# A change to a kernel

A Trainium2 kernel in raw Bass. Each change is traced through the code before it is run; then its result is given, and at the end why.

## The inputs

From the reference program:

~~~python
D_MODEL = 1024
BATCH = 1
SEQ = 256
DEPTH = 2
HEAD_DIM = 64
ATTN_SCALE = HEAD_DIM ** -0.5
ROPE_THETA = 10000.0
Q_BLOCK = 128
NEG_INF = -1e30
NORM_EPS = 1e-6
A_HEADS = D_MODEL // (4 * HEAD_DIM)
A_KV_HEADS = max(1, A_HEADS // 2)
A_WINDOW = 128
B_HEADS = D_MODEL // (4 * HEAD_DIM)
B_KV_HEADS = 1
CMP_STRIDE = 16
CMP_LEN = 2 * CMP_STRIDE
CMP_HIDDEN = 4 * HEAD_DIM
SLC_LEN = 64
SLC_TOPK = 16
NSA_WINDOW = 512
SLC_FORCED_SCORE = 1e9
C_HEAD_DIM = 128
C_HEADS = D_MODEL // (2 * C_HEAD_DIM)
CONV_WIDTH = 4
GDN_CHUNK = 64
D_FF_RAW = -(-8 * D_MODEL // 3)
D_FF = -(-D_FF_RAW // 256) * 256
A_Q = A_HEADS * HEAD_DIM
A_KV = A_KV_HEADS * HEAD_DIM
B_Q = B_HEADS * HEAD_DIM
B_KV = B_KV_HEADS * HEAD_DIM
B_GATES = 3 * B_HEADS
C_QK = C_HEADS * C_HEAD_DIM
MIX_WIDTH = A_Q + B_Q + C_QK
IN_SPLITS = (A_Q, A_KV, A_KV, B_Q, B_KV, B_KV, B_KV, B_KV, B_KV, B_KV, B_GATES, 3 * C_QK, C_QK, C_HEADS, C_HEADS)
IN_WIDTH = sum(IN_SPLITS)
N_HEADS = 16
A_HEADS_2 = 8
def setup_inputs(seed=0):
    out = dict(first_inputs(seed))
    for name, value in second_inputs(seed + 1).items():
        if name != "x":
            out[name + "_2"] = value
    return out
def setup_inputs(seed=0):
    import zlib
    import numpy as np
    out = dict(_drawn_inputs(seed))
    spreads = {}
    factors = {'attn_sinks': 5.828,
     'cmp_pe_k': 8.0,
     'cmp_pe_v': 3.861,
     'idx_k_norm_2': 3.211,
     'ffn_norm_2': 2.752,
     'conv_b_2': 2.769,
     'final_norm_2': 2.835}
    for name, (base, spread) in spreads.items():
        noise = np.random.default_rng([zlib.crc32(name.encode()), seed]).standard_normal(out[name].shape)
        drawn = base * np.exp(spread * noise) if base else spread * noise
        out[name] = jnp.asarray(drawn.astype(out[name].dtype))
    for name, factor in factors.items():
        out[name] = (out[name] * factor).astype(out[name].dtype)
    return out
~~~

## The kernel

This version passes the check below. Parts that the changes do not touch are left out, as marked.

~~~python
import concourse.bass as bass
from concourse import mybir
from contextlib import ExitStack
F32 = mybir.dt.float32
F32R = mybir.dt.float32r
ALU = mybir.AluOpType
ACT = mybir.ActivationFunctionType
AX = mybir.AxisListType
P = 128
S = 256
QT = S // P
D = 1024
KT = D // P
# ... lines 14 to 18 left out
CH = 512
HALF = KT * CH // 2
# ... lines 21 to 23 left out
ADA_FIRST = 2 * D // CH
SLOTS = 3
# ... lines 26 to 29 left out
N_CMP = S // 16 - 1
# ... lines 31 to 35 left out
NORM_AHEAD = 3
DEPTH = 3
LEVELS = 7
# ... lines 39 to 41 left out
MOD_COL = 256
# ... lines 43 to 65 left out
def hybrid_then_mixture(nc, xT, c, vec1, vec2, consts, dist, table, ada, w_mix, w_tok, w_cmp, w_out, w_gu, w_dn,
                        even_in, even_tail, odd_in, w_o2, w_up2, w_dn2, y, bias_dram,
                        bias_wide):
    phases = {}
    halves = []
    count = dict(chunk=0, event=0, tile=0)
    chunk_end = []
    ada_at = []
# ... lines 74 to 76 left out
        ph = phases[name] = dict(n0=count["chunk"], e0=count["event"], t0=count["tile"], u0=len(halves), chunks=len(kinds),
                                 at=[], kinds=kinds, tile_event=[])
        for j, kind in enumerate(kinds):
# ... lines 80 to 121 left out
    phase("down0", DOWN, FT * P // 2)
    phase("odd", ["columns", "tokens"] + ["columns"] * 3 + ["tokens"])
    phase("o1", OUT)
# ... lines 125 to 130 stand in the diff
    late = [u for l in range(L1) for u in range(phases[f"out{l}"]["u0"], phases[f"out{l}"]["u0"] + AHEAD)]
    norm_input = [None, "out0", "dn0", "out1", "dn1", None, "o0", "down0", "o1", "down1"]
    in_place = 4
# ... lines 134 to 142 left out
    with ctx:
# ... lines 144 to 148 left out
        ring = sb("ring", [P, SLOTS, KT * CH])
# ... lines 150 to 163 left out
        mod = sb("mod", [P, L1, 48])
        gain = sb("gain", [P, L1, 2, KT])
# ... lines 166 to 185 left out
        h_lo = split_part("h_lo", "h", 0, KT, S)
        mix_lo = split_part("mix_lo", "mix", 0, KT, S)
        hi_T = split_part("hi_T", "lg", 0, KT, S)
# ... lines 189 to 247 left out
        acc = view(18432, 2, CH)
# ... lines 249 to 263 left out
        bank = ctx.enter_context(nc.psum_tensor("bank", [P, 8, 512], F32))
# ... lines 265 to 268 left out
        def vec(l, name):
            at, n = V1[name]
            return v1[:, l, at:at + n]
# ... lines 272 to 284 left out
        first_in = sem("first_in")
        consts_in = sem("consts_in")
        half_in_first = sem("half_in_first")
        first_hi_ready = [sem(f"first_hi_ready{u}") for u in range(2)]
        first_lo_ready = [sem(f"first_lo_ready{u}") for u in range(2)]
# ... lines 290 to 292 left out
        slot_in = [sem(f"slot_in{s}") for s in range(SLOTS)]
        gemm_ready = sem("gemm_ready")
# ... lines 295 to 308 left out
        acc_ready = sem("acc_ready")
        rows_ready = sem("rows_ready")
        mod_ready = sem("mod_ready")
        late_in = [sem(f"late_in{half}") for half in range(2)]
        mod_read = sem("mod_read")
# ... lines 314 to 319 left out
        std_ready = sem("std_ready")
        hn_ready = sem("hn_ready")
        h_hi_ready = sem("h_hi_ready")
# ... lines 323 to 328 left out
        h_ready = sem("h_ready")
# ... lines 330 to 395 left out
        dve_chain = sem("dve_chain")
# ... lines 397 to 410 left out
        def hybrid_units(l):
# ... lines 412 to 422 left out
            def both(v):
# ... lines 424 to 445 left out
        def biased_units(q0, k0, v0, groups, bset, g0, sel, step=2):
# ... lines 447 to 478 left out
        def _(sp):
            sp.dma_start(c_in[:, :], c).then_inc(c_loaded, 16)
            def load(n, src, size):
                if n >= SLOTS:
                    kind, value = chunk_end[n - SLOTS]
                    sp.wait_ge(gemm_ready if kind == "event" else rows_ready, value)
                sp.dma_start(ring[:, n % SLOTS, 0:size], src).then_inc(slot_in[n % SLOTS], 16)
            def load_phase(name, src, per_chunk, size):
                ph = phases[name]
                n0, e0, chunks = ph["n0"], ph["e0"], ph["chunks"]
# ... lines 489 to 491 left out
                if turns > 1:
                    with sp.Fori(0, turns) as i:
                        for j in range(SLOTS):
                            sp.wait_ge(gemm_ready, i * (SLOTS * per_chunk) + e0 + per_chunk * (j + 1))
                            sp.dma_start(ring[:, (n0 + j) % SLOTS, 0:size].rearrange("p (a n) -> p a n", a=1),
                                         src[bass.ds(i * SLOTS + SLOTS + j, 1)].rearrange("a p n -> p a n"))\
                                .then_inc(slot_in[(n0 + j) % SLOTS], 16)
                    done = SLOTS * (turns + 1)
                else:
                    done = min(SLOTS, chunks)
                for j in range(done, chunks):
                    load(n0 + j, src[j], size)
            full = KT * CH
            def load_ada(m):
                load(ada_at[m], ada[m], full)
            for l in range(L1):
                if l == 0:
# ... lines 509 to 528 stand in the diff
                        for dst, src in ((cn[:, CN_FIRST:CNW], consts[:, CN_FIRST:CNW]),
                                         (v1[:, :, V1_FIRST:V1W], vec1[:, :, V1_FIRST:V1W])):
                            sp.dma_start(dst, src).then_inc(consts_in, 16)
                load(phases[f"tok{l}"]["n0"], w_tok[l], KT * TOKW)
                for j, at in enumerate(phases[f"in{l}"]["at"]):
                    size = KT * CMP_AT if j == 1 else full
                    load(at, w_mix[l][3 + j][:, 0:size], size)
# ... lines 536 to 539 left out
                if l == 0:
                    sp.dma_start(v2[:, :, :], vec2).then_inc(vec2_in, 16)
                    sp.wait_ge(tab_out, 16)
# ... lines 543 to 549 left out
            sp.wait_ge(wide_out, 16)
            sp.wait_ge(gemm_freed, phases["first"]["t0"])
            sp.dma_start(bias2[:, 0, :, :], skewed(0)).then_inc(bias_in, 16)
# ... lines 553 to 566 left out
        def _(pe):
            def chunk_in(n):
                pe.wait_ge(slot_in[n % SLOTS], 16 * (n // SLOTS + 1))
# ... lines 570 to 577 left out
            def split_half(u, cols):
                n, at, size, _ = halves[u]
                hi = hi_part(u, size).rearrange("p (k n) -> p k n", n=cols)
                lo = w_lo[:, n % SLOTS, at:at + size].rearrange("p (k n) -> p k n", n=cols)
                return hi, lo
            def half_in(u):
                pe.wait_ge(w_lo_ready, u + 1)
            def three(out, w_parts, x_parts, start, stop):
                (wh, wl), (xh, xl) = w_parts, x_parts
                nc.tensor.matmul(out, wh, xh, start=start, stop=False)
                nc.tensor.matmul(out, wh, xl, start=False, stop=False)
                return nc.tensor.matmul(out, wl, xh, start=False, stop=stop)
            def channel_tile(out, w, col, src, k0=0, ks=KT, width=P):
                (wh, wl), (xh, xl) = w, src
                for k in range(ks):
                    last = three(out, (wh[:, k, col:col + width], wl[:, k, col:col + width]),
                                 (xh[:, k0 + k, :], xl[:, k0 + k, :]), k0 + k == 0, k0 + k == KT - 1)
                return last
            def normalised(first):
                def wait(k):
                    pe.wait_ge(h_ready, first + k + 1)
                return wait
# ... lines 600 to 607 stand in the diff
                        last = three(bank[:, m, 0:S], (wh[:, k, cs], wl[:, k, cs]), (xh[:, k, :], xl[:, k, :]),
# ... lines 609 to 614 stand in the diff
                for k in range(ks):
                    last = three(out, (xh[:, k0 + k, qs], xl[:, k0 + k, qs]), (wh[:, k, lo:hi], wl[:, k, lo:hi]),
                                 k0 + k == 0, k0 + k == KT - 1)
                return last
# ... lines 619 to 628 stand in the diff
                        tile_free(name, 0)
                        first_tiles(w, src, ready)
                        continue
                    for m in range(cols // P):
# ... lines 633 to 644 stand in the diff
            def tokens_chunk(name, nn, j, first_bank=0, parts=(0, 1), between=None):
                for part in parts:
                    u = phases[name]["u0"] + 2 * nn + part
                    half_in(u)
                    w = split_half(u, CH // 2)
                    for qt in range(QT):
# ... lines 651 to 654 left out
                        if part == 1 or qt == QT - 1:
                            last.then_inc(gemm_ready, 1)
                        if between and qt == 0:
                            between()
            def norm_sums(n):
                for k in range(KT):
                    if n in added:
                        if 0 < k < KT - 2:
                            continue
                        if k == 0:
                            pe.wait_ge(sq_added, added.index(n) + 1)
# ... lines 666 to 672 left out
            def stream_on(count, src=cn[:, 0:CH]):
                for _ in range(count):
                    nc.tensor.matmul(bank[:, 6, :], const("ones"), src, start=True, stop=True)
            def ada_dots(m, to, i, count):
                chunk_in(ada_at[m])
                w = ring[:, ada_at[m] % SLOTS, :].rearrange("p (k n) -> p k n", k=KT)
                one_column = slice(COLS - 1 - i, 2 * COLS - 1 - i)
                for k in range(KT):
                    rows = slice(COLS * (k % 4), COLS * (k % 4) + COLS)
                    last = nc.tensor.matmul(bank[rows, to, :], c_wide[:, k, one_column], w[:, k, :],
# ... lines 683 to 693 stand in the diff
                pe.wait_ge(acc_ready, m + 1)
                for t in range(4):
                    rows = slice(COLS * t, COLS * t + COLS)
                    last = nc.tensor.matmul(bank[rows, to, 0:P], one_row[:, COLS - 1 - i:2 * COLS - 1 - i],
                                            late_sums[:, m % 2, t * P:t * P + P], start=i == 0, stop=i == count - 1,
                                            tile_position=(0, COLS * t))
                last.then_inc(mod_ready, 1)
            def turn_late(group):
                pe.wait_ge(late_copied, group + 1)
                nc.tensor.transpose(bank[:, 7, LATE_COL:LATE_COL + P], acc[:, 0, 0:P], ident).then_inc(late_turned, 1)
# ... lines 704 to 714 left out
                    last = nc.tensor.matmul(bank[:, U["bank"] + s // 2, (s % 2) * S:(s % 2) * S + U["w"]],
                                            U["q"][s], U["k"][s], start=True, stop=True)
# ... lines 717 to 728 left out
            def values(u):
                U = units[u]
                pe.wait_ge(pt_ready, u + 1)
                if U["start"] and evacs_before(u):
                    pe.wait_ge(o_evac, evacs_before(u))
                tiles = key_tiles(u)
                for heads in U["pv"]:
                    for kt, n in tiles:
                        for lo, hi, rows, col, v in heads:
                            last = nc.tensor.matmul(
                                bank[rows, 6, col * P:(col + hi - lo) * P], v(kt), pT[0:n, u % 2, kt, lo * P:hi * P],
                                start=U["start"] and kt == 0, stop=U["end"] and kt == tiles[-1][0])
                last.then_inc(pv_done, 1)
# ... lines 742 to 762 left out
            def log_decays(l):
# ... lines 764 to 766 left out
                for ch in range(NCH):
                    last = nc.tensor.matmul(bank[:, 4 + ch // 4, (ch % 4) * P:(ch % 4) * P + P], gB[:, ch, :], upper,
                                            start=True, stop=True)
# ... lines 770 to 776 stand in the diff
                    pe.wait_ge(consts_in, 16 * 2)
                token_major(l, 0)
                columns_chunk(conv_name, 2, 8, src, parts=(1,))
                for qt in range(QT):
                    tile_free(f"tok{l}", qt)
                for part in range(2):
                    u = phases[f"tok{l}"]["u0"] + part
                    half_in(u)
                    for qt in range(QT):
                        last = token_tile(bank[:, qt, 0:TOKW], split_half(u, TOKW), 0, TOKW, src, qt,
                                          KT // 2 * part, KT // 2)
                        if part == 1 or qt == QT - 1:
                            last.then_inc(gemm_ready, 1)
# ... lines 790 to 967 left out
            def out_half(l, half, k0, k1):
                ph = phases[f"out{l}"]
                half_in(ph["u0"] + half)
                wh, wl = split_half(ph["u0"] + half, CH // 2)
                for m in range(2):
                    cs = slice(m * P, m * P + P)
# ... lines 974 to 978 left out
            def unsplit_chunk(name, n):
                ph = phases[name]
                done = KT * wide.index(name) + min(wide.index(name) + 1, L1)
# ... lines 982 to 985 left out
                for k in range(KT):
                    pe.wait_ge(unscaled_ready, done + k + 1)
                    for t in (2, 3, 0, 1):
                        if k == 0 and t == 1:
                            pe.wait_ge(gemm_freed, ph["t0"])
                        cs = slice(t % 2 * P, t % 2 * P + P)
# ... lines 992 to 1028 left out
            def down(name, done):
                ph = phases[name]
                def part_sum(j, part):
                    u = ph["u0"] + (j + 2 * part if j < 2 else 2 * j + part)
                    half_in(u)
                    wh, wl = split_half(u, P)
                    both, right = bank[:, 4 + j % 3, :], bank[:, 4 + j % 3, S:2 * S]
# ... lines 1036 to 1043 left out
                    last.then_inc(gemm_ready, 1)
                def next_modulation(j):
                    if name == "dn0" and j in NEXT_ADA:
                        if j == NEXT_ADA[0]:
                            pe.wait_ge(mod_read, 2)
# ... lines 1049 to 1052 left out
                pe.wait_ge(hidden_ready, done - 5)
# ... lines 1054 to 1056 left out
                pe.wait_ge(hidden_ready, done)
# ... lines 1058 to 1065 left out
                        if name == "dn0" and j == KT - 1 and part == 0:
                            turn_late(1)
            pe.wait_ge(tables_in, 16 * 2)
            for a in range(2):
# ... lines 1070 to 1086 stand in the diff
                    pe.wait_ge(mod_read, 4)
                    norm_sums(n)
                    stream_on(4)
                pe.wait_ge(tab_copied, 2)
                m = ADA_L * l + ADA_FIRST
# ... lines 1092 to 1096 left out
            def woven_halves(t0, h0):
                def taken(tiles):
                    pe.wait_ge(gemm_freed, t0 + tiles)
                def columns_half(i, j):
                    half_in(h0 + i)
                    w = split_half(h0 + i, CH // 2)
                    for m in range(2):
                        taken(max(j + m - 2, 0))
                        channel_tile(bank[:, WOVEN[(j + m) % 3], 0:S], w, m * P, (hi_T, h_lo)).then_inc(gemm_ready, 1)
                def tokens_half(i, j, part):
                    half_in(h0 + i)
                    w = split_half(h0 + i, CH // 2)
                    for qt in range(QT):
# ... lines 1110 to 1113 left out
                        if part == 1 or qt == QT - 1:
                            last.then_inc(gemm_ready, 1)
                return taken, columns_half, tokens_half
            def out_part(l, half, k0, k1, tiles=(0, 1)):
                out = phases[f"o{l}"]
                half_in(out["u0"] + half)
                wh, wl = split_half(out["u0"] + half, CH // 2)
                for m in tiles:
# ... lines 1122 to 1124 left out
                    cs = slice(m * P, m * P + P)
# ... lines 1126 to 1178 left out
                nc.tensor.matmul(bank[:, 6, 0:S], const("halves"), tmp[:, 0, :], start=True, stop=True)\
# ... lines 1180 to 1330 left out
        def _(act):
            ch = Chain(act, act_chain)
            def norm_squares(n, scale=None, shift=None):
# ... lines 1334 to 1338 left out
                for j in range(4):
# ... lines 1340 to 1355 left out
                    if scale is not None:
                        if j == 0 and shift is not None:
                            nc.scalar.activation(unscaled[:, :, S], shift, ACT.Copy).then_inc(unscaled_ready, 1)
# ... lines 1359 to 1361 left out
                act.wait_ge(ssq_ready, own_gap.index(n) + 1)
                nc.scalar.activation(std[:, :], bank[:, 7, 0:S], ACT.Sqrt, bias=const("eps"), scale=1.0 / D)\
                    .then_inc(std_ready, 1)
                if scale is not None:
                    unscaled_tiles(3)
                elif ph:
# ... lines 1368 to 1375 stand in the diff
                    else:
                        ins = nc.scalar.activation(hi_T[:, k, :], h[:, k, :], ACT.Identity, bias=shift[:, k:k + 1])
                    ins.then_inc(h_hi_ready, 1)
            def high(u, turn=None, late_now=False):
                if u >= len(halves) or u in unsplit or ((u in late or u in own_home) and not late_now):
                    return
                n, at, size, _ = halves[u]
                slot, arrived = n % SLOTS, 16 * (n // SLOTS + 1)
                if at == 0:
                    act.wait_ge(slot_in[slot], arrived if turn is None else turn * 16 + arrived)
                if u in own_home:
                    act.wait_ge(scores_ready, stages[own_home[u]][0] + 4)
                elif u >= AHEAD:
                    used = halves[u - AHEAD * (2 if u - AHEAD in unsplit else 1)][3]
                    act.wait_ge(gemm_ready, used if turn is None else turn * (4 * SLOTS) + used)
                nc.scalar.activation(hi_part(u, size), ring[:, slot, at:at + size], ACT.Copy)\
# ... lines 1392 to 1411 stand in the diff
                nc.scalar.activation(dst, src, func).then_inc(gemm_freed, 1)
            def exps(u):
                U, b = units[u], units[u]["b"]
# ... lines 1415 to 1428 left out
            def take_conv(l, t):
                act.wait_ge(gemm_ready, phases[f"conv{l}"]["tile_event"][t])
                nc.scalar.activation(conv_in[:, t, 3:3 + S], bank[:, t % 4, 0:S], ACT.Copy)
                nc.scalar.activation(conv[:, t, :], bank[:, t % 4, 0:S], ACT.Copy,
                                     scale=vec(l, "conv")[:, 36 + t:37 + t]).then_inc(gemm_freed, 1)
            def four(ap):
                return ap.rearrange("p (a n) -> p a n", a=4)
            def rows_of(l, part):
                for cc in range(2):
# ... lines 1438 to 1446 left out
                    else:
                        for i in range(GH):
                            at = 160 + GH * cc + i
                            last = nc.scalar.activation(vb[:, GH * cc + i, :], bank[:, b, i * P:i * P + P], ACT.Copy,
                                                        scale=small[:, at:at + 1])
# ... lines 1452 to 1504 left out
            def mixing(l):
# ... lines 1506 to 1564 left out
                for cc in range(2):
# ... lines 1566 to 1572 left out
                    nc.scalar.activation(small[:, at], small[:, 144 + GH * cc:148 + GH * cc], ACT.Sqrt,
                                         bias=const("eps"), scale=1.0 / GD).then_inc(o_std, 1)
                    if cc == 0:
                        act.wait_ge(o_evac, evacs_before(stages[f"hybrid{l}"][1]))
                        nc.scalar.activation(hi_T[:, 2:4, :], mix[:, 2:4, :], ACT.Copy).then_inc(mix_hi_ready, 1)
# ... lines 1578 to 1586 left out
            def late_rows(m, at):
                act.wait_ge(mod_ready, m + 1)
                nc.scalar.activation(acc[:, 0, 0:P], bank[:, at, 0:P], ACT.Copy).then_inc(late_copied, 1)
# ... lines 1590 to 1595 left out
            nc.scalar.activation(c_silu[:, :], c_in[:, :], ACT.Silu).then_inc(c_ready, 1)
            act.wait_ge(tab_ready, 1)
            for a in range(2):
# ... lines 1599 to 1607 stand in the diff
                if l:
                    norm_squares(n)
                if l == 0:
# ... lines 1611 to 1617 stand in the diff
                input_columns(l)
                mixing(l)
                norm_squares(n + 1, gain[:, l, 1, :], mod[:, l, 24:32])
                norm_high(n + 1, mod[:, l, 24:32])
                ph = phases[f"gu{l}"]
                def gate_chunk(j, turn=None):
                    step = 0 if turn is None else turn * (4 * SLOTS)
# ... lines 1625 to 1628 left out
                    for b in range(2):
# ... lines 1630 to 1634 left out
                        act.wait_ge(gemm_ready, step + ph["e0"] + 4 * j + 2 * b + 1)
                        act.wait_ge(gemm_freed, step + ph["t0"] + 4 * j + 2 * b - 2)
                        nc.scalar.activation(sg[:, b, :], bank[:, 2 * b, 0:S], ACT.Silu).then_inc(sg_ready, 1)
                        high(ph["u0"] + 2 * j + b + AHEAD, turn)
                    act.wait_ge(gemm_freed, step + ph["t0"] + 4 * j + 4)
# ... lines 1640 to 1649 left out
            def squares_and_high(l, n):
                u0 = phases[late_norms[l]]["u0"]
                for k in range(KT):
# ... lines 1653 to 1660 left out
                    if l == 0:
                        nc.scalar.activation(late_squares[:, at, S:2 * S], x[:, k, :], ACT.Square,
                                             scale=const("final1")[:, k:k + 1])
# ... lines 1664 to 1799 left out
            for l, woven_layer in enumerate((even_layer, odd_layer)):
# ... lines 1801 to 1807 left out
                def value_chunk(j, turn=None):
                    step = 0 if turn is None else turn * (4 * SLOTS)
# ... lines 1810 to 1845 left out
        def _(dve):
            V = nc.vector
            ch = Chain(dve, dve_chain)
            def rms(n):
                dve.wait_ge(std_ready, own_gap.index(n) + 1)
                ch(V.reciprocal(rstd[:, :], std[:, :]))
            def normalise_tile(k, scale, out, sig):
                V.scalar_tensor_tensor(out=out[:, k, :], in0=x[:, k, :], scalar=scale[:, k:k + 1], in1=rstd[:, :],
                                       op0=ALU.mult, op1=ALU.mult).then_inc(sig, 1)
            def normalise_into(n, scale, out, sig):
                rms(n)
                for k in range(KT):
                    normalise_tile(k, scale, out, sig)
            def normalise(n, scale, shift=None):
# ... lines 1860 to 1874 stand in the diff
                    else:
                        ins = V.scalar_tensor_tensor(out=h_lo[:, k, :], in0=h[:, k, :], scalar=shift[:, k:k + 1],
                                                     in1=hi_T[:, k, :].bitcast(F32), op0=ALU.add, op1=ALU.subtract)
                    ins.then_inc(h_ready, 1)
                    if k + NORM_AHEAD < KT:
                        normalise_tile(k + NORM_AHEAD, scale, h, hn_ready)
                if norm_input[n] and not before:
                    low(phases[norm_input[n]]["u1"] - 1 + AHEAD)
            def low(u, turn=None, late_now=False):
# ... lines 1884 to 1888 left out
                V.tensor_tensor(w_lo[:, n % SLOTS, at], ring[:, n % SLOTS, at], hi_part(u, size).bitcast(F32),
                                ALU.subtract).then_inc(w_lo_ready, 3 if u + 1 in unsplit else 1)
            def scale_tiles(name):
                ph = phases[name]
                dve.wait_ge(gemm_ready, ph["e0"] + 4)
# ... lines 1894 to 1898 left out
            def first_low(u, piece):
                slot, at = halves[u][0] % SLOTS, piece * HALF // 2
                of = slice(u * HALF + at, u * HALF + at + HALF // 2)
                if piece:
                    dve.wait_ge(w_hi_ready, u + 1)
                else:
                    dve.wait_ge(first_hi_ready[u], 1)
                V.tensor_tensor(w_lo[:, slot, of], ring[:, slot, of], w_hi[:, u, at:at + HALF // 2].bitcast(F32), ALU.subtract)\
                    .then_inc(w_lo_ready if piece else first_lo_ready[u], 1)
# ... lines 1908 to 2014 left out
            def rope(l, t):
# ... lines 2016 to 2019 left out
                V.tensor_tensor(rot[:, t, :], tmp[:, 0, :], tmp[:, 1, :], ALU.add).then_inc(rope_done, 1)
# ... lines 2021 to 2032 left out
            def convolution(l, part):
                cw = vec(l, "conv").rearrange("p (j t) -> p j t", j=4)
                dve.wait_ge(gemm_freed, phases[f"conv{l}"]["t0"] + 4 * part + 4)
                for tap in range(3):
                    if tap:
                        ch.wait()
                    for t in range(4 * part, 4 * part + 4):
                        ins = V.scalar_tensor_tensor(out=conv[:, t, :], in0=conv_in[:, t, tap:tap + S],
                                                     scalar=cw[:, tap, t:t + 1], in1=conv[:, t, :],
                                                     op0=ALU.mult, op1=ALU.add)
# ... lines 2043 to 2045 left out
                            ch.mark(ins)
            def input_columns(l):
                u0 = phases[f"conv{l}"]["u0"]
# ... lines 2049 to 2057 stand in the diff
                convolution(l, 1)
                lows(7, 9)
                convolution(l, 2)
                lows(9, 10)
# ... lines 2062 to 2064 left out
                V.tensor_scalar(ga, ga, 1.0, None, ALU.add).then_inc(g_arg, 1)
# ... lines 2066 to 2083 left out
            def mixing(l):
# ... lines 2085 to 2116 left out
                def update(lv):
                    done = l * 2 * (LEVELS - 1) + 2 * (lv - 1)
# ... lines 2119 to 2177 left out
                for cc in range(2):
                    cs = slice(cc * P, cc * P + P)
# ... lines 2180 to 2229 left out
            def residual(name, gate, late=None):
# ... lines 2231 to 2235 left out
                for k in range(KT):
# ... lines 2237 to 2253 left out
                    if late:
                        l, n, gain = late
# ... lines 2256 to 2263 left out
                    if norm_input.index(name) in added and k in (4, 6):
                        dve.wait_ge(sq_ready, sq_before[norm_input.index(name)] + k // 2)
                        ch(V.tensor_tensor(h[:, 0:2, :], h[:, 0:2, :], h[:, k - 2:k, :], ALU.add))
                        if k == 6:
                            V.tensor_tensor(h[:, 0, :], h[:, 0, :], h[:, 1, :], ALU.add).then_inc(sq_added, 1)
# ... lines 2269 to 2282 left out
            def modulation(l, m0, m1):
                at = MOD_COL + 4 * ADA_L * l
                ch(V.tensor_tensor(mod[:, l, 4 * m0:4 * m1], bank[:, 7, at + 4 * m0:at + 4 * m1],
                                   vec(l, "ada_b")[:, 4 * m0:4 * m1], ALU.add))
# ... lines 2287 to 2291 left out
                ins = V.tensor_tensor(by_chunk(mod[:, l, 4 * m0:4 * m1]), turned, by_chunk(vec(l, "ada_b")[:, 4 * m0:4 * m1]), ALU.add)
# ... lines 2293 to 2295 left out
                else:
                    ch(ins)
            def norm_gain(l, part):
# ... lines 2299 to 2322 stand in the diff
                dve.wait_ge(w_lo_ready, phases[f"out{l}"]["u0"] + AHEAD)
                residual(f"out{l}", mod[:, l, 16:24])
                normalise(n + 1, gain[:, l, 1, :], mod[:, l, 24:32])
                ph = phases[f"gu{l}"]
                def gate_chunk(j, turn=None):
                    step = 0 if turn is None else turn * (4 * SLOTS)
# ... lines 2329 to 2333 left out
                    for b in range(2):
                        dve.wait_ge(sg_ready, tiles + FT * l + 2 * j + b + 1)
                        if first:
                            dve.wait_ge(tile_scaled, 4 * l + 2 * b + 2)
                            V.scalar_tensor_tensor(out=act_T[:, b, :], in0=bank[:, WIDE_BANK + 2 * b + 1, 0:S],
                                                   scalar=shift_sums[:, 2 * b + 1:2 * b + 2], in1=sg[:, b, :],
                                                   op0=ALU.add, op1=ALU.mult).then_inc(gemm_freed, 2)
                            continue
                        dve.wait_ge(gemm_ready, step + ph["e0"] + 4 * j + 2 * b + 2)
# ... lines 2343 to 2506 left out
            for l, woven_layer in enumerate((even_layer, odd_layer)):
# ... lines 2508 to 2513 left out
                def value_chunk(j, turn=None):
                    step = 0 if turn is None else turn * (4 * SLOTS)
# ... lines 2516 to 2523 left out
                    for b in range(2):
                        dve.wait_ge(cv_ready, tiles + FT * l + 2 * j + b + 1)
                        for tap in (1, 0):
                            shift = 2 - tap
# ... lines 2528 to 2557 left out
        def _(pool):
# ... lines 2559 to 2576 left out
            def weigh(m, half, m_next):
                k0 = KT // 2 * half
# ... lines 2579 to 2637 left out
def shape_constants():
# ... lines 2639 to 2660 left out
    end = np.arange(N_CMP)[None, :] * 16 + 31
# ... lines 2662 to 2678 left out
def kernel(**inputs):
# ... lines 2680 to 2698 left out
    w_mix, w_tok, vec1 = [], [], []
    for l in range(L1):
# ... lines 2701 to 2704 left out
        three = np.concatenate([pack(first[:, CH:CH + CH // 2]), pack(first[:, CH + CH // 2:]), np.zeros((P, KT * P), np.float32)], axis=1)
# ... lines 2706 to 2723 left out
    parts.update(final1=cols(a["final_norm"]), final2=cols(a["final_norm_2"]),
                 knorm=np.concatenate([knorm, knorm])[:, None])
# ... lines 2726 to 2760 left out
~~~

## The check

Each version is built for the chip and then run in the instruction-level simulator with its race detector on. The run must end, and the outputs must be finite and agree with the reference within bounds. A version can fail by a data race, a semaphore race, a deadlock, NaN or inf, wrong values, a read of memory that it has not written, or a refusal by the build. The simulator fills memory that was never written with NaN and refuses most reads of bytes that still belong to an earlier tile. The race detector takes semaphore waits and drains, with what follows from them, as order. Queue order serves between TensorE's matmuls and transposes, except in the row-tile case below; on another engine it does not order a compute instruction's write after an earlier compute instruction's read, whatever the distance. It also counts as data races, when nothing orders them, two engines on one PSUM bank and 32-partition quadrant, reads included; two matmuls from different row tiles of one tiling mode into one bank and quadrant; and two Pool instructions in which different Q7 cores both read or both write the same 16 partitions, the cores being counted from each operand's start partition. A wait on an engine's compute instruction covers its earlier compute instructions. Most reads of SBUF or PSUM bytes last written under another tensor's name are refused, padding included.

## Change 1, to the kernel above

~~~diff
--- before.py
+++ after.py
@@ -125,6 +125,16 @@
     phase("up1", UP)
     phase("down1", DOWN, FT * P // 2)
     ada_at.extend([None] * 2)
+    def place(n):
+        return {0: 0, 2: 1, ADA_FIRST: 2, 1: 3, 3: 4}.get(n, n + 1)
+    listed, chunk_end = chunk_end, [None] * (len(chunk_end) + 1)
+    for n, end in enumerate(listed):
+        chunk_end[place(n)] = end
+    chunk_end[place(2)], chunk_end[place(1)], chunk_end[ADA_FIRST + 1] = listed[1], listed[2], listed[ADA_FIRST]
+    halves = [(place(n), *rest) for n, *rest in halves]
+    for ph in phases.values():
+        ph["n0"], ph["at"] = place(ph["n0"]), [place(n) for n in ph["at"]]
+    ada_at = [n if n is None else place(n) for n in ada_at]
     ada_alone = [m for m in range(ADA) if ada_at[m] is None]
     on_pe = [m for m in range(ADA) if ada_at[m] is not None]
     own_home = {phases[f"o{l}"]["u0"] + AHEAD: f"{name}" for l, name in enumerate(("even", "odd"))}
@@ -509,20 +519,22 @@
                     for dst, src in ((dist_sb[:, :, :], dist), (table_sb[:, :], table)):
                         sp.dma_start(dst, src).then_inc(tables_in, 16)
                     load_ada(0)
-                    load_ada(1)
+                    load_ada(2)
                     for dst, src in ((x[:, :, :], xT), (cn[:, 0:CN_FIRST], consts[:, 0:CN_FIRST]),
                                      (v1[:, :, 0:V1_FIRST], vec1[:, :, 0:V1_FIRST])):
                         sp.dma_start(dst, src).then_inc(first_in, 16)
-                    for m in range(2, ADA_FIRST):
-                        load_ada(m)
+                    at = phases["conv0"]["at"][0]
+                    both = ring[:, at % SLOTS, :].rearrange("p (a k n) -> p a k n", a=2, k=KT)
+                    both_from = w_mix[0][0].rearrange("p (a k n) -> p a k n", a=2, k=KT)
+                    sp.dma_start(both[:, :, 0:KT // 2, :], both_from[:, :, 0:KT // 2, :]).then_inc(half_in_first, 16)
+                    load_ada(1)
+                    load_ada(3)
+                    for part in range(2):
+                        sp.dma_start(both[:, part, KT // 2:KT, :], both_from[:, part, KT // 2:KT, :])\
+                            .then_inc(slot_in[at % SLOTS], 16)
                 m = ADA_L * l + ADA_FIRST
                 for j, at in enumerate(phases[f"conv{l}"]["at"]):
                     if l == j == 0:
-                        kind, value = chunk_end[at - SLOTS]
-                        sp.wait_ge(rows_ready, value)
-                        sp.dma_start(ring[:, at % SLOTS, 0:HALF], w_mix[0][0][:, 0:HALF]).then_inc(half_in_first, 16)
-                        sp.dma_start(ring[:, at % SLOTS, HALF:2 * HALF], w_mix[0][0][:, HALF:2 * HALF])\
-                            .then_inc(slot_in[at % SLOTS], 16)
                         continue
                     load(at, w_mix[l][j], full)
                     if l == 0 and j == 1:
@@ -600,8 +612,6 @@
             def first_tiles(w, src, ready):
                 (wh, wl), (xh, xl) = w, src
                 for k in range(KT):
-                    if k == KT // 2:
-                        half_in(0)
                     ready(k)
                     for m in range(2):
                         cs = slice(m * P, m * P + P)
@@ -609,6 +619,37 @@
                                      k == 0, k == KT - 1)
                         if k == KT - 1:
                             last.then_inc(gemm_ready, 1)
+            def opening_tiles(src, ready):
+                w = [split_half(u, CH // 2) for u in range(2)]
+                xh, xl = src
+                def part(t, k):
+                    wh, wl = w[t // 2]
+                    cs = slice(t % 2 * P, t % 2 * P + P)
+                    last = three(bank[:, t, 0:S], (wh[:, k, cs], wl[:, k, cs]), (xh[:, k, :], xl[:, k, :]), k == 0, k == KT - 1)
+                    if k == KT - 1:
+                        last.then_inc(gemm_ready, 1)
+                pe.wait_ge(first_lo_ready[0], 1)
+                for k in range(KT // 2):
+                    ready(k)
+                    for t in range(2):
+                        part(t, k)
+                ada_dots(1, 5, 0, 2)
+                ada_dots(3, 5, 1, 2)
+                pe.wait_ge(first_lo_ready[1], 1)
+                for t in (2, 3):
+                    for k in range(KT // 2):
+                        part(t, k)
+                    if t == 2:
+                        columns_of(1, 2, 2, 4, 4)
+                half_in(0)
+                for k in range(KT // 2, KT):
+                    ready(k)
+                    for t in range(2):
+                        part(t, k)
+                half_in(1)
+                for t in (2, 3):
+                    for k in range(KT // 2, KT):
+                        part(t, k)
             def token_tile(out, w, lo, hi, src, qt, k0=0, ks=KT):
                 (wh, wl), (xh, xl) = w, src
                 qs = slice(qt * P, qt * P + P)
@@ -619,10 +660,7 @@
             def columns_chunk(name, nn, j, src, ready=None, first_bank=0, parts=(0, 1), between=None):
                 for part in parts:
                     u = phases[name]["u0"] + 2 * nn + part
-                    if u < 2:
-                        pe.wait_ge(first_lo_ready[u], 1)
-                    else:
-                        half_in(u)
+                    half_in(u)
                     cols = halves[u][2] // KT
                     w = split_half(u, cols)
                     if ready and j + part == 0:
@@ -633,12 +671,6 @@
                         t = j + 2 * part + m
                         tile_free(name, t)
                         out = bank[:, (first_bank + t) % 4, 0:S]
-                        if u == 1 and m == 0:
-                            channel_tile(out, w, m * P, src, 0, KT // 2)
-                            half_in(u)
-                            rest = [part_w[:, KT // 2:KT, :] for part_w in w]
-                            channel_tile(out, rest, m * P, src, KT // 2, KT // 2).then_inc(gemm_ready, 1)
-                            continue
                         channel_tile(out, w, m * P, src).then_inc(gemm_ready, 1)
                         if between and m == 0:
                             between()
@@ -683,11 +715,11 @@
                                             start=i == 0 and k < 4, stop=i == count - 1 and k >= 4,
                                             tile_position=(0, COLS * (k % 4)))
                 last.then_inc(rows_ready, 2)
-            def columns_of(m0, count):
-                pe.wait_ge(acc_ready, m0 + count)
+            def columns_of(m0, count, step=1, done=None, to=7):
+                pe.wait_ge(acc_ready, done or m0 + count)
                 at = MOD_COL + 4 * m0
                 for t in range(4):
-                    last = nc.tensor.matmul(bank[:, 7, at + t:at + 4 * count:4], acc[:, 0, t * P:t * P + P],
+                    last = nc.tensor.matmul(bank[:, to, at + t:at + 4 * step * count:4 * step], acc[:, 0, t * P:t * P + P],
                                             const("pick")[:, 0:count], start=True, stop=True)
                 last.then_inc(mod_ready, count)
             def late_row(m, to, i, count):
@@ -770,7 +802,10 @@
                 last.then_inc(gc_ready, 1)
             def input_columns(l, ready):
                 conv_name, name, src = f"conv{l}", f"in{l}", (hi_T, h_lo)
-                columns_chunk(conv_name, 0, 0, src, ready)
+                if l == 0:
+                    opening_tiles(src, ready)
+                else:
+                    columns_chunk(conv_name, 0, 0, src, ready)
                 columns_chunk(conv_name, 1, 4, src)
                 columns_chunk(conv_name, 2, 8, src, parts=(0,))
                 if l == 0:
@@ -1070,17 +1105,12 @@
                 last = nc.tensor.matmul(bank[0:16, a, 0:BIAS_W], table_sb[:, :], dist_sb[:, a, :], start=True, stop=True)
             last.then_inc(tab_ready, 1)
             pe.wait_ge(c_ready, 1)
-            ada_dots(0, 2, 0, ADA_FIRST)
-            ada_dots(1, 2, 1, ADA_FIRST)
+            ada_dots(0, 4, 0, 2)
+            ada_dots(2, 4, 1, 2)
             pe.wait_ge(first_in, 16 * 3)
+            columns_of(0, 2, 2, 2, 5)
             norm_sums(0)
-            ada_dots(2, 2, 2, ADA_FIRST)
-            pe.wait_ge(std_ready, 1)
-            stream_on(4, x[:, 0:2, :])
-            ada_dots(3, 2, 3, ADA_FIRST)
-            stream_on(2, x[:, 0:2, :])
-            columns_of(0, ADA_FIRST)
-            stream_on(4, x[:, 0:2, :])
+            stream_on(8, x[:, 0:2, :])
             n = 0
             for l in range(L1):
                 if l:
@@ -1368,8 +1398,11 @@
                     high(ahead[-1])
             def norm_high(n, shift=None):
                 for k in range(KT):
-                    if n == 0 and k in (NORM_AHEAD, NORM_AHEAD + 2):
-                        first_high(1, k // (NORM_AHEAD + 1))
+                    if n == 0 and k == KT // 2:
+                        ada_rows(2, 2, 5)
+                        first_high(0, 1)
+                    if n == 0 and k == KT // 2 + 2:
+                        first_high(1, 1)
                     act.wait_ge(hn_ready, KT * split_norms.index(n) + k + 1)
                     if shift is None:
                         ins = nc.scalar.activation(hi_T[:, k, :], h[:, k, :], ACT.Copy)
@@ -1392,20 +1425,20 @@
                     .then_inc(w_hi_ready, 3 if u + 1 in unsplit else 1)
             def first_high(u, piece):
                 slot = halves[u][0] % SLOTS
-                if u == 0:
+                if piece:
+                    act.wait_ge(slot_in[slot], 16 * 2)
+                else:
                     act.wait_ge(half_in_first, 16)
-                else:
-                    act.wait_ge(slot_in[slot], 16 * (halves[u][0] // SLOTS + 1))
                 at = piece * HALF // 2
                 nc.scalar.activation(w_hi[:, u, at:at + HALF // 2], ring[:, slot, u * HALF + at:u * HALF + at + HALF // 2], ACT.Copy)\
                     .then_inc(w_hi_ready if piece else first_hi_ready[u], 1)
             def late_high(l, u0, u1):
                 for u in range(u0, u1):
                     high(phases[f"out{l}"]["u0"] + u, late_now=True)
-            def ada_rows(m0, count, at):
-                act.wait_ge(rows_ready, 2 * on_pe.index(m0) + 2 * count)
-                if m0:
-                    act.wait_ge(mod_ready, m0)
+            def ada_rows(before, count, at):
+                act.wait_ge(rows_ready, 2 * (sum(n < before for n in on_pe) + count))
+                if before:
+                    act.wait_ge(mod_ready, before)
                 nc.scalar.activation(acc[:, 0, :], bank[:, at, :], ACT.Copy).then_inc(acc_ready, count)
             def take(name, j, dst, src, func=ACT.Copy):
                 act.wait_ge(gemm_ready, phases[name]["tile_event"][j])
@@ -1599,9 +1632,9 @@
                 nc.scalar.activation(tab_rows[:, a, :], bank[0:16, a, 0:BIAS_W], ACT.Copy).then_inc(tab_copied, 1)
             act.wait_ge(tab_copied, 2)
             act.dma_start(bias_dram.rearrange("a h d -> h a d"), tab_rows[:, :, :]).then_inc(tab_out, 16)
+            ada_rows(0, 2, 4)
             act.wait_ge(first_in, 16 * 3)
             norm_squares(0)
-            ada_rows(0, ADA_FIRST, 2)
             n = 0
             for l in range(L1):
                 m = ADA_L * l + ADA_FIRST
@@ -1611,7 +1644,7 @@
                     act.wait_ge(tab_out, 16)
                 if l == 0:
                     first_high(0, 0)
-                    first_high(0, 1)
+                    first_high(1, 0)
                 norm_high(n, mod[:, l, 0:8])
                 if l == 0:
                     high(2)
@@ -1860,15 +1893,10 @@
                 before = norm_input[n] in ("out0", "out1", "o0", "o1")
                 if before:
                     low(phases[norm_input[n]]["u1"] - 1 + AHEAD)
-                if n:
-                    rms(n)
+                rms(n)
                 for k in range(NORM_AHEAD):
                     normalise_tile(k, scale, h, hn_ready)
-                if n == 0:
-                    first_low(0, 0)
                 for k in range(KT):
-                    if n == 0 and k == 2:
-                        first_low(0, 1)
                     dve.wait_ge(h_hi_ready, KT * split_norms.index(n) + k + 1)
                     if shift is None:
                         ins = V.tensor_tensor(h_lo[:, k, :], h[:, k, :], hi_T[:, k, :].bitcast(F32), ALU.subtract)
@@ -2049,9 +2077,6 @@
                 def lows(i0, i1):
                     for i in range(i0, i1):
                         low(u0 + i)
-                if l == 0:
-                    first_low(1, 0)
-                    first_low(1, 1)
                 lows(AHEAD if l else 2, 5)
                 convolution(l, 0)
                 lows(5, 7)
@@ -2299,24 +2324,55 @@
                 return V.scalar_tensor_tensor(out=gain[:, l, part, :], in0=mod[:, l, 24 * part + 8:24 * part + 16],
                                               scalar=1.0, in1=vec(l, ("norm_mix", "norm_ffn")[part]),
                                               op0=ALU.add, op1=ALU.mult)
+            def half_modulation(part):
+                def of_part(ap):
+                    return ap.rearrange("p (a n) -> p a n", a=2)[:, :, 4 * part:4 * part + 4]
+                dve.wait_ge(mod_ready, 2 * part + 2)
+                ch(V.tensor_tensor(of_part(mod[:, 0, 0:16]), of_part(bank[:, 5 - part, MOD_COL:MOD_COL + 16]),
+                                   of_part(vec(0, "ada_b")[:, 0:16]), ALU.add))
+                at = slice(4 * part, 4 * part + 4)
+                return V.scalar_tensor_tensor(out=gain[:, 0, 0, at], in0=mod[:, 0, 8 + 4 * part:12 + 4 * part], scalar=1.0,
+                                              in1=vec(0, "norm_mix")[:, at], op0=ALU.add, op1=ALU.mult)
+            def first_normalise(scale, shift):
+                def low_tiles(k0):
+                    for k in (k0, k0 + 1):
+                        dve.wait_ge(h_hi_ready, k + 1)
+                        V.scalar_tensor_tensor(out=h_lo[:, k, :], in0=h[:, k, :], scalar=shift[:, k:k + 1],
+                                               in1=hi_T[:, k, :].bitcast(F32), op0=ALU.add, op1=ALU.subtract).then_inc(h_ready, 1)
+                def two_tiles(k0):
+                    for k in (k0, k0 + 1):
+                        normalise_tile(k, scale, h, hn_ready)
+                dve.wait_ge(first_in, 16 * 3)
+                ch(half_modulation(0))
+                rms(0)
+                two_tiles(0)
+                first_low(0, 0)
+                low_tiles(0)
+                two_tiles(2)
+                low_tiles(2)
+                first_low(1, 0)
+                half_modulation(1).then_inc(mod_read, 1)
+                dve.wait_ge(mod_read, 1)
+                two_tiles(4)
+                first_low(0, 1)
+                low_tiles(4)
+                two_tiles(6)
+                first_low(1, 1)
+                low_tiles(6)
             V.memset(c_wide[:, :, :], 0.0).then_inc(c_zeroed, 1)
             ch(V.memset(one_row[:, :], 0.0))
             ch(V.memset(one_row[:, COLS - 1:COLS], 1.0))
             V.memset(conv_in[:, :, 0:3], 0.0).then_inc(act_ready, 1)
             dve.wait_ge(act_ready, 1)
             dve.wait_ge(c_ready, 1)
-            rms(0)
             n = 0
             for l in range(L1):
                 if l:
                     ch(V.memset(conv_in[:, :, 0:3], 0.0))
                 if l == 0:
-                    dve.wait_ge(first_in, 16 * 3)
-                    dve.wait_ge(mod_ready, ADA_FIRST)
-                    modulation(0, 0, ADA_FIRST)
-                    norm_gain(0, 0).then_inc(mod_read, 1)
-                    dve.wait_ge(mod_read, 1)
-                normalise(n, gain[:, l, 0, :], mod[:, l, 0:8])
+                    first_normalise(gain[:, 0, 0, :], mod[:, 0, 0:8])
+                else:
+                    normalise(n, gain[:, l, 0, :], mod[:, l, 0:8])
                 m = ADA_L * l + ADA_FIRST
                 input_columns(l)
                 mixing(l)
~~~

### Trace

1. The diff, in order.
- Renumbering: `place` permutes chunk numbers; `chunk_end`, `halves`, `n0`, `at` and `ada_at` follow. Slots are n % 3.
- SP: load order is ada 0, ada 2, k 0-3 of both conv halves, ada 1, ada 3, then k 4-7 in two DMAs. Semaphores `half_in_first`, `slot_in`.
- PE: `opening_tiles` replaces the l = 0 path of `columns_chunk`. Banks 0-3, `first_lo_ready`, `h_ready`, `w_lo_ready`.
- `columns_of` gains step, done and bank. `ada_dots` uses banks 4 and 5. The PE `std_ready` wait goes.
- ACT: `ada_rows` twice, and `first_high` pieces in a new order.
- DVE: `half_modulation` and `first_normalise` replace modulation, gain and normalise for n = 0.

2. Chunk map. ADA_FIRST = 2*1024/512 = 4. Old 0,1,2,3,4 become 0,3,1,4,2, and old 5 becomes 6. Number 5 is never loaded. `ada_at` starts [0,3,1,4]. `chunk_end[0]` is the first rows event (2), `[1]` = `listed[1]` (4), `[3]` = `listed[2]` (6), `[4]` = `listed[3]` (8). PE issues dots 0, 2, 1, 3, so each value matches the chunk that ends there. `chunk_end[5]` is the conv chunk's end, and chunk 8 (slot 2) waits on it.

3. Slot counts. `chunk_in`: ada 0 waits slot 0 at 16; ada 2 slot 1 at 16; ada 1 (n = 3) slot 0 at 32; ada 3 (n = 4) slot 1 at 32. Slot 2 gets 16 + 16 from the two k 4-7 DMAs, so chunk 8 arrives at 16*(8//3+1) = 48. Could the two in-flight DMAs on `slot_in[2]` satisfy a wait early? The only wait below 48 is `act.wait_ge(slot_in[slot], 16 * 2)`, the full sum of both. The Trainium skill's DMA page warns of partial fills when two in-flight transfers share a semaphore; 32 here needs every engine of both.

4. Data layout. `(a k n)` with a = 2, k = 8, n = 256 gives HALF = 2048 per half. The first DMA fills elements 0-1023 of each half, exactly what `first_high(u, 0)` reads at at = 0. Piece 1 reads 1024-2047, filled by the later DMAs. `w_lo` uses slot 2 in both `first_low` and `split_half`, since `halves[0]` and `halves[1]` now hold n = 2.

5. PE opening. Tables go to banks 0, 1, then `ada_dots(0, 4, 0, 2)` and `ada_dots(2, 4, 1, 2)`. The start flag is set for i = 0, k < 4 on each of four quadrants, and stop falls at i = 1. Rows 0 and 1 of each quadrant hold m = 0 and 2. ACT `ada_rows(0,2,4)` waits rows_ready 4 and gives acc_ready 2. `columns_of(0,2,2,2,5)` writes 256+t and 264+t of bank 5, which are columns 4m+t for m = 0, 2. mod_ready becomes 2.

6. `half_modulation(0)` reads bank 5, items 0-3 and 8-11: shift and scale of k 0-3, matching step 5. Part 1 reads bank 4, items 4-7 and 12-15, and `columns_of(1,2,2,4,4)` writes 260+t and 268+t. These match. All three operands are [P,2,4], with only one in PSUM.

7. Does `ada_dots(1, 5, 0, 2)` overwrite bank 5 before DVE has read it? All 512 columns are overwritten. Before it PE runs `ready(0)`, a wait for h_ready 1, raised in `low_tiles(0)` after `half_modulation(0)` on DVE; a wait on an engine's compute instruction covers its earlier compute instructions. Closed, as a conflict as well as a lost value.

8. Bank 5 read by ACT in `ada_rows(2,2,5)`: rows_ready 2*(2+2) = 8, both dots done. `acc` is overwritten only after mod_ready 2, when `columns_of(0)` has read it. Bank 4 is rewritten after acc_ready 4, past ACT's bank 4 read. DVE reads it at mod_ready 4; PE meanwhile uses bank 3, then stops at `half_in(0)`, which DVE raises only after that read.

9. The removed `pe.wait_ge(std_ready, 1)` guarded bank 7. `stream_on` now writes bank 6, and `columns_of` writes 5 and 4. Later printed PE work lies beyond h_ready waits, and DVE's `rms(0)` waits for std_ready first. The missing `tile_free(name, 0)`: banks 0, 1 were last read by ACT's table copies, and `pe.wait_ge(tab_copied, 2)` stands before `input_columns`. Banks 2, 3 have no earlier printed reader.

10. Deadlock by hand.
- ACT: `first_high(0,0)`, `first_high(1,0)`, k 0-3 on hn 1-4.
- DVE: hn 2, first_lo[0], h 2, hn 4, h 4, first_lo[1], then a wait for mod_ready 4.
- PE: tiles 0, 1 for k 0-3, dots 1 and 3 (SP loads need rows 2 and 4, met), tile 2, then a wait for acc_ready 4.
- ACT at k = 4 needs rows 8 and mod 2, both met, so acc is 4, then mod 4. DVE goes on to hn 6.
- `first_low(0,1)` needs w_hi_ready 1, raised by ACT at k = 4 after slot_in[2] 32; SP reached those DMAs after rows 4.
- At k = 6 ACT raises w_hi_ready 2 before waiting for hn 7. DVE has hn 8, then `first_low(1,1)`, h 8. PE finishes tiles 0-3. No cycle.

11. Same-engine DVE hazards. `ch(...)` follows the mod write and the part 0 gain write. Part 1 gain is covered by `dve.wait_ge(mod_read, 1)`. `low_tiles` reads h[k] behind h_hi_ready k+1, which follows hn_ready k+1. ACT reads shift column k >= 4 behind hn 5, after that mod write. Totals of mod_read (1), hn_ready (8), h_ready (8), w_lo_ready (2), acc_ready (4) and mod_ready (4) are unchanged for later waits.

12. PSUM groups. Tiles 0-3 sit in four banks with start at k = 0 and stop at k = 7; nothing else writes those banks between the halves. The Trainium skill's PSUM page confines the bit clear to the written bank and quadrants, so `columns_of` in bank 4 disturbs none. gemm_ready rises 1, 2 for tiles 0, 1 and 3, 4 for tiles 2, 3, in the order ACT's takes expect.

13. `first_tiles` loses `half_in(0)`, but for l = 1 `half_in(u)` stands at the top of the part loop. No u < 2 reaches `columns_chunk` now.

14. `acc = view(18432, 2, CH)` lives earlier and longer: it is written before `norm_squares(0)` and again at k = 4. Its neighbours in the view, and the squares' destination, are left out. Nothing printed shows an overlap.

15. `low`'s remaining waits and the Pool body are also left out. Printed `high` waits use the renumbered `halves`, so slot reuse follows through slot_in.

16. Weighing. No fault follows from the printed lines. The riskiest new access is `ada_dots(1, 5, 0, 2)` over the modulation columns in bank 5, closed by `pe.wait_ge(h_ready, first + k + 1)`. The residual risk is aliasing of `acc`, which would be a data race. The forecast is a pass.

Verdict before the run: it passes the check (chance of passing: 84 in 100).

### Result

The version passed the check. It also gave the right result on a Trainium2 chip.

## Why change 1 passed

A near version failed with a data race:

~~~text
PsumBankConflict: PSUM bank conflict (core 0): DVE READ(bank) and the earlier PE WRITE(bank) both use PSUM bank 7, partitions 0-31, and nothing orders them: the earlier instruction is PE instruction #24 and engine DVE is only synchronized with PE instructions through #22.
Prior Instruction I-508 :  PE Matmult out=[dt.float32@bank_set+3584:[[4096, 128], [1, 256]]] in=[dt.float32@h_set+256:[[2048, 128], [1, 256]], dt.float32@cn_set:[[2334, 128], [1, 128]]] start_tensor_calc=False stop_tensor_calc=False tile_size=(128, 128) tile_position=(0, 0) 
[cut]
~~~

From that version to this one:

~~~diff
--- before.py
+++ after.py
@@ -641,5 +641,5 @@
                         part(t, k)
                     if t == 2:
-                        columns_of(1, 2, 2, 4)
+                        columns_of(1, 2, 2, 4, 4)
                 half_in(0)
                 for k in range(KT // 2, KT):
@@ -716,9 +716,9 @@
                                             tile_position=(0, COLS * (k % 4)))
                 last.then_inc(rows_ready, 2)
-            def columns_of(m0, count, step=1, done=None):
+            def columns_of(m0, count, step=1, done=None, to=7):
                 pe.wait_ge(acc_ready, done or m0 + count)
                 at = MOD_COL + 4 * m0
                 for t in range(4):
-                    last = nc.tensor.matmul(bank[:, 7, at + t:at + 4 * step * count:4 * step], acc[:, 0, t * P:t * P + P],
+                    last = nc.tensor.matmul(bank[:, to, at + t:at + 4 * step * count:4 * step], acc[:, 0, t * P:t * P + P],
                                             const("pick")[:, 0:count], start=True, stop=True)
                 last.then_inc(mod_ready, count)
@@ -1109,5 +1109,5 @@
             ada_dots(2, 4, 1, 2)
             pe.wait_ge(first_in, 16 * 3)
-            columns_of(0, 2, 2, 2)
+            columns_of(0, 2, 2, 2, 5)
             norm_sums(0)
             stream_on(8, x[:, 0:2, :])
@@ -2329,5 +2329,5 @@
                     return ap.rearrange("p (a n) -> p a n", a=2)[:, :, 4 * part:4 * part + 4]
                 dve.wait_ge(mod_ready, 2 * part + 2)
-                ch(V.tensor_tensor(of_part(mod[:, 0, 0:16]), of_part(bank[:, 7, MOD_COL:MOD_COL + 16]),
+                ch(V.tensor_tensor(of_part(mod[:, 0, 0:16]), of_part(bank[:, 5 - part, MOD_COL:MOD_COL + 16]),
                                    of_part(vec(0, "ada_b")[:, 0:16]), ALU.add))
                 at = slice(4 * part, 4 * part + 4)
~~~

The easiest place to break is the early modulation read. `columns_of(0, 2, 2, 2, 5)` now stands before `norm_sums(0)`, and `half_modulation(0)` reads at mod_ready 2, before its `rms(0)` waits for the norm. PE may then still be summing squares.

The near version put these columns in bank 7 and read `bank[:, 7, MOD_COL:MOD_COL + 16]`. The message shows a PE matmul from `h_set` at `bank_set+3584`, which is bank 7, columns 0-255. DVE is ordered only through PE #22, and this is #24. It is likely one of `norm_sums(0)`; the DVE read is not printed, likely `half_modulation(0)`. The columns are disjoint (256-271), so the bank decides.

The rule is in the check text, the message and the Trainium skill's PSUM page: a TensorE write and a VectorE read in one bank and quadrant must be ordered. That page measured PSUM_COLLISION on trn2 for disjoint columns too; the near version on a chip is not run.

`to` and `5 - part` move part 0 to bank 5 and part 1 to bank 4. Bank 5 is next written by `ada_dots(1, 5, 0, 2)`, behind `ready(k)`. In the kernel before change 1, `columns_of(0, ADA_FIRST)` followed `norm_sums(0)` and DVE waited for mod_ready 4, which covered the sums.

The trace in hindsight. The forecast was right. Steps 5 to 8 decided it: part 0 in bank 5, part 1 in bank 4, and bank 5 rewritten only after h_ready. They never set the early DVE read against `norm_sums(0)` in bank 7, the near version's conflict, so that reason is missing. Step 9 is false in "`stream_on` now writes bank 6": its body is unchanged and wrote bank 6 before. The recounts of slots (32, then 48), rows_ready 8 and columns 256-271 hold. Step 14 rested on left-out lines for `acc`, and step 15 on those of `low` and Pool. The pass settles these doubts for the simulator; the chip's right result covers the run made.

To carry over. When a PE result is produced earlier so that VectorE can read it sooner, list the PE writes issued after its signal that VectorE does not wait for before the read, up to PE's next wait that follows from that read. Check that none targets the same PSUM bank and quadrant, even at disjoint columns.
